# A change to a kernel

A Trainium2 kernel in raw Bass. Each change is traced through the code before it is run; then its result is given, and at the end why.

## The inputs

From the reference program:

~~~python
D_MODEL = 2048
BATCH = 1
SEQ = 256
DEPTH = 1
ATTN_WIDTH = D_MODEL // 2
HEAD_DIM_ATTN = 128
N_HEADS_ATTN = ATTN_WIDTH // HEAD_DIM_ATTN
DILATION_PATTERNS = ((128, 1), (512, 4), (2048, 16))
RET_WIDTH = D_MODEL // 2
N_HEADS_RET = 4
RET_V_DIM = RET_WIDTH // N_HEADS_RET
RET_QK_DIM = RET_V_DIM // 2
RET_CHUNK = 128
MIX_WIDTH = ATTN_WIDTH + RET_WIDTH
IN_SPLIT_SIZES = (ATTN_WIDTH, ATTN_WIDTH, ATTN_WIDTH, ATTN_WIDTH,
                  N_HEADS_RET * RET_QK_DIM, N_HEADS_RET * RET_QK_DIM, RET_WIDTH, RET_WIDTH)
IN_PROJ_WIDTH = sum(IN_SPLIT_SIZES)
IN_SPLIT_IDX = tuple(int(i) for i in np.cumsum(IN_SPLIT_SIZES)[:-1])
NORM_EPS = 1e-6
MASK_VALUE = -1e30
DEPTH_2 = 2
N_A = DEPTH_2 // 2
N_B = DEPTH_2 - N_A
A_QK_DIM = 128
A_V_DIM = 2 * A_QK_DIM
A_HEADS = D_MODEL // A_V_DIM
A_WIDTH = A_HEADS * A_V_DIM
B_HEAD_DIM = 128
B_HEADS = D_MODEL // B_HEAD_DIM
B_WIDTH = B_HEADS * B_HEAD_DIM
BLOCK = 128
NEG = -1e30
EPS = 1e-5
_drawn_inputs = setup_inputs
def setup_inputs(seed=0):
    out = dict(first_inputs(seed))
    for name, value in second_inputs(seed + 1).items():
        if name != "x":
            out[name + "_2"] = value
    return out
def setup_inputs(seed=0):
    import zlib
    import numpy as np
    out = dict(_drawn_inputs(seed))
    spreads = {}
    factors = {'norm_gain': 8.0,
     'b_ada': 3.62,
     'final_gain': 2.694,
     'b_mod_2': 5.839,
     'a_lam_k2_2': 8.0,
     'a_subln_g_2': 8.0,
     'kv_b_mod_2': 8.0}
    for name, (base, spread) in spreads.items():
        noise = np.random.default_rng([zlib.crc32(name.encode()), seed]).standard_normal(out[name].shape)
        drawn = base * np.exp(spread * noise) if base else spread * noise
        out[name] = __import__('jax').numpy.asarray(drawn.astype(out[name].dtype))
    for name, factor in factors.items():
        out[name] = (out[name] * factor).astype(out[name].dtype)
    return out
~~~

## The kernel

This version passes the check below. Parts that the changes do not touch are left out, as marked.

~~~python
import math
from contextlib import ExitStack
import numpy as np
import concourse.bass as bass
from concourse import mybir
F32 = mybir.dt.float32
F32R = mybir.dt.float32r
ALU = mybir.AluOpType
ACT = mybir.ActivationFunctionType
P = 128
D = 2048
SEQ = 256
TT = SEQ // P
KT = D // P
CHUNK = 512
STEP_KT = 2
STEPS = KT // STEP_KT
# ... lines 18 to 24 stand in the diff
RET_HEADS = 4
DIFF_HEADS = 8
FOX_HEADS = 16
# ... lines 28 to 45 left out
STEP_AT = [{h: s for s, h in enumerate(STEP_HALVES)}] + 2 * [{2 * s: s for s in range(1, 19)}]
# ... lines 47 to 75 left out
FRONT += [((q, kt), (q, kt + 1)) for q, kt in
          [(3, 0), (5, 0), (8, 0), (6, 0), (8, 2), (6, 2), (0, 2), (1, 2), (9, 0), (9, 2), (9, 4), (6, 4), (0, 4),
           (1, 4), (7, 0), (7, 2), (7, 4), (0, 6), (1, 6), (6, 6), (7, 6)]
          + [(q, kt) for q in (2, 4, 3, 5) for kt in (2, 4, 6)]
          + [(q, kt) for kt in (8, 10, 12, 14) for q in (2, 4, 3, 5)]
# ... lines 81 to 86 stand in the diff
LOW_AT.update({kt: ROW_AT[2 * kt + 1] + 2 for kt in range(8, KT)})
SHIFT_AT = {1: 3}
SHIFT_AT.update({kt: ROW_AT[2 * kt + 1] + (3 if kt < 8 else 2) for kt in range(2, KT)})
# ... lines 90 to 95 left out
WEIGHT_CHUNKS = sum(n for _, _, n, _ in WEIGHT_RUNS)
# ... lines 97 to 106 left out
def gemv_steps(pair):
    n = PAIR_TILES.get(pair, 0)
    first = HEAD_TILES + sum(k for p, k in PAIR_TILES.items() if p < pair)
    if pair == 4:
        return [(h, first + i) for i, h in enumerate((0, 1, 3, 4, 6, 9, 10))]
    begin, end = {3: (0, 16), 5: (0, 15), 8: (1, 9), 18: (1, 9), 22: (0, 7), 9: (6, 16), 19: (5, 16)}.get(pair, (1, 14))
    return [(begin + i * ((end - begin) / n), first + i) for i in range(n)]
def evac_at(pair):
    return 4 * (pair - sum(p < pair for p in UNIT_PAIRS))
def units_before(pair):
    return UNITS_OF_PAIR * sum(p < pair for p in UNIT_PAIRS)
# ... lines 118 to 123 left out
def rounds_at(pair, h):
# ... lines 125 to 127 left out
    if pair in TURN_ENDS and h == TURN_END_AT:
        return [(TURN_ENDS[pair], r) for r in range(GATED_ROUNDS, TURNS)]
# ... lines 130 to 195 left out
def two_blocks(nc, a, out):
# ... lines 197 to 217 left out
    HEAD_ROOTS = {key: n for n, key in enumerate(k for k in ROOTS if k[0] == "head")}
    ROOTS = {key: n for n, key in enumerate(ROOTS)}
    with ExitStack() as ctx:
# ... lines 221 to 224 left out
        def sem(name):
            return ctx.enter_context(nc.semaphore(name))
        resid = sb("resid", [P, TT, D])
        act_parts = sb("act_parts", [P, KT, 2, SEQ], F32R)
        act_hi, act_lo = act_parts[:, :, 0], act_parts[:, :, 1]
        with nc.sbuf_tensor("late_hi", [P, COVER - LEAD, STEP_KT, CHUNK], F32R) as late_hi, \
                nc.sbuf_tensor("rest_of_q_and_k", [P, (2 * TT - 1) * D], F32), \
                nc.sbuf_tensor("early_hi", [P, LEAD, STEP_KT, CHUNK], F32R) as early_hi:
            pass
        area = sb("area", [P, 3, TT, D])
        Q, K, V = 0, 1, 2
        heads = area[:].rearrange("p w t (u n) -> p w (t u) n", n=SEQ)
        w_hi = sb("w_hi", [P, LEAD, STEP_KT, CHUNK], F32R)
        with nc.sbuf_tensor("raw", [P, SLOTS, STEP_KT, CHUNK], F32) as raw:
            pass
        w_lo = sb("w_lo", [P, SLOTS, STEP_KT, CHUNK], F32R)
        gw = sb("gw", [P, GEMV_RING, D])
        c_act = sb("c_act", [P, D])
# ... lines 243 to 267 left out
        ident = sb("ident", [P, P])
# ... lines 269 to 275 left out
        side = sb("side", [P, 2, CHUNK])
        banks = [psum(f"bank{i}", [P, CHUNK]) for i in range(8)]
        acc_banks, t_bank, s_banks, o_bank = banks[0:4], banks[4], banks[5:7], banks[7]
        ident_landed = sem("ident_landed")
        vecs_landed = sem("vecs_landed")
        c_landed = [sem(f"c_landed{i}") for i in range(2)]
        decays_landed = sem("decays_landed")
# ... lines 283 to 291 stand in the diff
        hi_ready = sem("hi_ready")
        lo_ready = sem("lo_ready")
        half_used = sem("half_used")
# ... lines 295 to 302 left out
        head_kept = sem("head_kept")
# ... lines 304 to 310 left out
        gemv_used = sem("gemv_used")
# ... lines 312 to 324 left out
        unit_kept = sem("unit_kept")
        dve_chain = sem("dve_chain")
        consts_ready = sem("consts_ready")
# ... lines 328 to 333 stand in the diff
        sigmoid_to_dve = sem("sigmoid_to_dve")
        lam_products = sem("lam_products")
        lam_exped = sem("lam_exped")
# ... lines 337 to 351 left out
        def spare(n):
            return probs[:, n % 3 * CHUNK:(n % 3 + 1) * CHUNK]
# ... lines 354 to 359 left out
            if isinstance(value, int) and value <= 0:
                return
            eng.wait_ge(s, value)
# ... lines 363 to 368 stand in the diff
            return decay_table(h + 1) if h + 1 < RET_HEADS else side[:, 1]
        def q_cols(layer, u):
# ... lines 371 to 373 left out
        def k_src(layer, u, tt):
            if is_ret(layer, u):
                c = q_cols(layer, u) + HEAD
                return area[:, Q, tt, c:c + HEAD]
            return area[:, K, tt, u * HEAD:(u + 1) * HEAD]
# ... lines 379 to 388 left out
        def blocks(layer):
            return ((0, 256), (256, 512)) if layer == 0 else ((0, 128), (128, 384))
# ... lines 391 to 406 stand in the diff
        def part(q, tt):
            if q in (6, 7):
                return area[:, K, tt, 1024 + (q - 6) * CHUNK:1024 + (q - 5) * CHUNK]
            which, col = (V, 1024 + (q - 8) * CHUNK) if q >= 8 else (q // 2, q % 2 * CHUNK)
            return area[:, which, tt, col:col + CHUNK]
        def part_scale(q):
            return QK_SCALE if q in (0, 1, 7) else 1.0
        def turn_bank(m, r):
            return banks[4 + r % TURN_BANKS]
        def row_places(layer):
            return area[:, K, 1], area[:, Q, 1]
        def y_place(layer):
            return V if layer else Q
# ... lines 420 to 432 left out
        MOD_SRC = ([(a["t_ada"], D * i) for i in range(3)] + [(a["t_mod0"], D * i) for i in range(3)]
                   + [(a["t_kv_mod"], D * i) for i in range(2)] + [(a["t_mod1"], D * i) for i in range(3)])
        DECAY_LOADS, DECAY_LOADS_AT, BIAS_LOADS_AT = 4, 60, 56
        gate_rows = nc.dram_tensor("gate_rows", (3, D), F32, kind="Internal").ap()
        forget_sums = nc.dram_tensor("forget_sums", (FOX_HEADS, 384), F32, kind="Internal").ap()
# ... lines 438 to 446 stand in the diff
                            (side[:, 0], a["t_fwd"]), (side[:, 1], a["t_bwd"]))[n]
                sp.dma_start(dst, src).then_inc(decays_landed, 16)
            def load_step(row, j):
                sp.dma_start(raw[:, j % SLOTS].rearrange("p k n -> p (k n)"), w_steps[bass.ds(row, P), :]
# ... lines 451 to 457 stand in the diff
                load_step(k * P, k)
                if k == DECAY_LOADS_AT:
                    sp.wait_ge(head_lo, KT)
                if 0 <= k - DECAY_LOADS_AT < DECAY_LOADS:
                    decay_load(k - DECAY_LOADS_AT)
                if 0 <= k - BIAS_LOADS_AT < 2:
                    i = k - BIAS_LOADS_AT
                    sp.dma_start(bias[:, i], a["t_dil"][i]).then_inc(bias_first, 16)
            with sp.Fori(0, WEIGHT_CHUNKS) as i:
                for j in range(STEPS):
                    k = FRONT_STEPS + j
                    sp.wait_ge(half_used, i * STEPS + (k - SLOTS + 1))
                    load_step(i * (STEPS * P) + k * P, j)
            for n in range(2 * TT):
                tt, cols = n // 2, slice(n % 2 * D // 2, (n % 2 + 1) * D // 2)
                sp.wait_ge(resid_ready, 2 * TT + n + 1)
                sp.dma_start(out[0, tt * P:(tt + 1) * P, cols], resid[:, tt, cols]).then_inc(stored, 16)
            sp.wait_ge(stored, 16 * 2 * TT)
        @block.gpsimd
        def _(pool):
# ... lines 478 to 485 stand in the diff
                b, k = mod_at(g)
                src, row = MOD_SRC[b]
                pool.dma_start(dst, src[row + k * P:row + (k + 1) * P].rearrange("p (t n) -> p t n", t=TT)
                               ).then_inc(landed, 16)
                if b - 1 in GATES and k == GEMV_RING - 1:
# ... lines 491 to 495 left out
            def inverse_root(key):
# ... lines 497 to 503 left out
                elif key[0] == "x":
                    pool.wait_ge(consts_ready, 1)
                    pool.wait_ge(x_squared, TT)
                    nc.gpsimd.tensor_scalar(mean_sq[:], square_sums[:], 1.0 / D, NORM_EPS,
# ... lines 508 to 523 left out
            def loads_after(pair):
                steps = gemv_steps(pair)
                for h in range(PAIR_STEPS):
                    if steps_of(pair, h):
                        layer, s = steps_of(pair, h)
                        if root_at(layer, s) is not None:
                            inverse_root(("head", layer, root_at(layer, s)))
                    for i, (at, g) in enumerate(steps):
                        if h <= at < h + 1 and g + GEMV_RING < MODS * KT:
                            if pair in NORM_PAIR and i == max(len(steps) - GEMV_RING, 0):
                                inverse_root(("norm", NORM_PAIR.index(pair), 0))
                                pool.wait_ge(raw_landed[LEAD - 1], 16 * (2 * pair + 3))
                            load(g + GEMV_RING)
                    if steps_of(pair, h):
                        layer, s = steps_of(pair, h)
                        if layer == 2 and 2 <= s + 1 < UNITS[2]:
                            mask_row(s + 1)
# ... lines 541 to 551 stand in the diff
                loads_after(p)
                if p == max(PAIR_TILES):
                    store_gate(2)
                if p in NORM_PAIR:
                    inverse_root(("norm", NORM_PAIR.index(p), 1))
                if p == PAIRS - 1:
                    for tt in range(TT):
                        inverse_root(("norm", 2, tt))
# ... lines 560 to 576 stand in the diff
                        held = in_bank_before(n, q, later)
                        if held and held[1]:
                            pe.wait_ge(evacuated, 2 * (CLOSED[1].index(held[0]) + 1))
# ... lines 580 to 582 left out
                for i, (q, kt) in enumerate(FRONT[n]):
# ... lines 584 to 588 left out
                    for tt in range(TT):
                        dst = banks[2 * bank_of(q, later) + tt][:]
                        hi = act_hi[:, kt, tt * P:(tt + 1) * P]
                        lo = act_lo[:, kt, tt * P:(tt + 1) * P]
                        nc.tensor.matmul(dst, hi, w_hi[:, n % LEAD, i], start=(kt == first), stop=False)
                        nc.tensor.matmul(dst, hi, w_lo[:, n % SLOTS, i], start=False, stop=False)
                        last = nc.tensor.matmul(dst, lo, w_hi[:, n % LEAD, i], start=False, stop=(kt == stop - 1))
                last.then_inc(half_used, 1)
            def turn_round(m, src, r):
                wait(pe, turned_lo, TURNS * (m - 1) + (r - TURN_BANKS + 1 if r >= TURN_BANKS else 0))
                bank = turn_bank(m, r)
                for k in range(2):
                    for tt in range(TT):
                        kt = 2 * r + k
                        last = nc.tensor.transpose(bank[:, k * SEQ + tt * P:k * SEQ + (tt + 1) * P],
                                                   src[:, tt, kt * P:(kt + 1) * P], ident[:])
# ... lines 605 to 616 left out
            def unit_half(p, h):
# ... lines 618 to 625 left out
                for k in range(UNIT_KT):
                    kt = UNIT_KT * a + k
                    cols = slice(k * P, (k + 1) * P)
                    if kt == 0:
                        nc.tensor.matmul(bank[:], hi[:, cols], act_parts[:, kt].rearrange("p b t -> p (b t)"),
                                         start=True, stop=False)
                    last = nc.tensor.matmul(bank[:, 0:SEQ], lo[:, cols], act_hi[:, kt], start=False, stop=False)
                    if kt:
                        last = nc.tensor.matmul(bank[:], hi[:, cols], act_parts[:, kt].rearrange("p b t -> p (b t)"),
# ... lines 635 to 641 left out
            def tile_products(c, j, k, tt, w=None):
                kt = STEP_KT * j + k
                w = w_hi[:, j % LEAD] if w is None else w
                dst = acc_banks[2 * c + tt][:]
                hi = act_hi[:, kt, tt * P:(tt + 1) * P]
                lo = act_lo[:, kt, tt * P:(tt + 1) * P]
                nc.tensor.matmul(dst, hi, w[:, k], start=(kt == 0), stop=False)
                nc.tensor.matmul(dst, hi, w_lo[:, j % SLOTS, k], start=False, stop=False)
                return nc.tensor.matmul(dst, lo, w[:, k], start=False, stop=(kt == KT - 1))
# ... lines 651 to 686 left out
            def tile_round(m, i):
                tt, q = TILE_ROUNDS[i]
                wait(pe, turned_lo, TURNS * (m - 1) + (i - TURN_BANKS + 1 if i >= TURN_BANKS else 0))
                for k in range(4):
                    kt = 4 * q + k
                    last = nc.tensor.transpose(turn_bank(m, i)[:, k * P:(k + 1) * P],
                                               resid[:, tt, kt * P:(kt + 1) * P], ident[:])
                last.then_inc(turned, 1)
            def normed_pair(m, layer):
                p = TURN_PAIR[m]
                done = TURNS * (m - 1)
# ... lines 698 to 733 left out
                for h in range(COVER, PAIR_STEPS):
                    if h < STEPS:
                        pe.wait_ge(turned_hi, done + TURNS)
                        pe.wait_ge(turned_lo, done + TURNS)
                    half(p, h)
            def turn_rounds(p, h):
                for m, r in rounds_at(p, h):
# ... lines 741 to 751 left out
                    pe.wait_ge(gated, 8 * layer + TT * (2 * r * P // CHUNK + 1))
                    turn_round(m, area[:, y_place(layer)], r)
            def begun_pair(p):
                m = TURN_PAIR.index(p)
                for h in range(PAIR_STEPS):
                    if p in UNIT_PAIRS and h in (0, 2):
                        pe.wait_ge(turned_hi, TURNS * (m - 1) + (h + 2) * TURNS // 4)
                        pe.wait_ge(turned_lo, TURNS * (m - 1) + (h + 2) * TURNS // 4)
                    elif p not in UNIT_PAIRS and h < STEPS:
                        pe.wait_ge(turned_hi, TURNS * (m - 1) + h + 1)
                        pe.wait_ge(turned_lo, TURNS * (m - 1) + h + 1)
# ... lines 763 to 782 left out
            def scores_step(layer, s):
                units, u0 = UNITS[layer], UNIT0[layer]
                if layer == 0 and s < units:
# ... lines 786 to 789 left out
                    for tt in range(TT):
                        nc.tensor.transpose(t_bank[:, tt * P:(tt + 1) * P], area[:, Q, tt, c:c + HEAD], ident[:])
                    for tt in range(TT):
                        last = nc.tensor.transpose(t_bank[:, SEQ + tt * P:SEQ + (tt + 1) * P],
                                                   k_src(layer, u, tt), ident[:])
                    last.then_inc(t_ready, 1)
                if 0 <= s - 1 < units:
# ... lines 797 to 800 left out
                    else:
                        pe.wait_ge(unit_kept, FIRST_Q_UNIT[layer] + u + 1)
                        q, k = heads[:, Q, u], heads[:, K, u]
# ... lines 804 to 809 left out
                    else:
                        for tt, (c0, c1) in enumerate(blocks(layer)):
# ... lines 812 to 814 left out
            def values_step(layer, s):
                units, u0, o0 = UNITS[layer], UNIT0[layer], OUT0[layer]
                if has_probs(layer, s - 2):
# ... lines 818 to 824 left out
                    for tt, (c0, c1) in enumerate(blocks(layer)):
                        for j in range((c1 - c0) // P):
                            at = j * SEQ + tt * P if layer == 0 else (tt if j == 0 else 2) * P
                            last = nc.tensor.transpose(t_bank[:, at:at + P], src[:, c0 + j * P:c0 + (j + 1) * P],
                                                       ident[:])
                    last.then_inc(t_ready, 1)
                if 0 <= s - 3 < units and out_of(layer, s - 3) is not None:
# ... lines 832 to 845 left out
                    for tt in range(TT):
                        keys = TT if layer == 0 else tt + 1
                        for j in range(keys):
                            at = j * SEQ + tt * P if layer == 0 else (tt if j == 0 else 2) * P
                            last = nc.tensor.matmul(o_bank[:, tt * w:(tt + 1) * w], pt[:, at:at + P],
                                                    area[:, V, j, c:c + w], start=(j == 0), stop=(j == keys - 1))
                    last.then_inc(weighed, 1)
            def forget_scores():
                pe.wait_ge(forget_split, 2)
                pe.wait_ge(t_free, T[("forget_rows",)])
                dst = t_bank[0:FOX_HEADS, 0:SEQ]
                for kt in range(KT):
                    nc.tensor.matmul(dst, wf_hi[:, kt], act_hi[:, kt], start=(kt == 0), stop=False)
                    nc.tensor.matmul(dst, wf_lo[:, kt], act_hi[:, kt], start=False, stop=False)
                    last = nc.tensor.matmul(dst, wf_hi[:, kt], act_lo[:, kt], start=False, stop=(kt == KT - 1))
                last.then_inc(t_ready, 1)
            def forget_turn():
                pe.wait_ge(forget_copied, 1)
                pe.wait_ge(t_free, T[("forget",)])
                for tt in range(TT):
                    last = nc.tensor.transpose(t_bank[:, tt * FOX_HEADS:(tt + 1) * FOX_HEADS],
                                               side[0:FOX_HEADS, 0, tt * P:(tt + 1) * P],
                                               ident[0:FOX_HEADS, 0:FOX_HEADS])
# ... lines 869 to 904 left out
            attention_pair(26)
            begun_pair(27)
# ... lines 907 to 913 stand in the diff
                act.wait_ge(raw_landed[j % SLOTS], landed)
                wait(act, half_used, half + (1 - LEAD))
# ... lines 916 to 920 left out
            def decay_powers(n):
# ... lines 922 to 925 left out
                nc.scalar.activation(decay_table(n), side[:, 0], ACT.Exp, scale=decay[:, n:n + 1])
                nc.scalar.activation(decay_other(n), side[:, 1], ACT.Exp,
# ... lines 928 to 934 left out
            def silu_gate(layer):
                def copy_out(i, p0, c):
                    if p0 == GATE_PAIR[0]:
                        act.wait_ge(decay_used, RET_HEADS)
                    for tt in range(TT):
                        wait(act, gated, i * 4 + (8 * layer + 4 * (p0 - GATE_PAIR[layer]) + 2 * c + tt - 1))
                        nc.scalar.activation(side[:, tt], acc_banks[2 * c + tt][:], ACT.Silu).then_inc(evacuated, 1)
                return copy_out
            def split_early(p, h):
                act.wait_ge(raw_landed[h], 16 * (2 * p + 1))
                nc.scalar.copy(early_hi[:, h], raw[:, h]).then_inc(hi_ready, 1)
            def split_late(p, n):
                act.wait_ge(raw_landed[COVER + n], 16 * (2 * p + 2))
                nc.scalar.copy(late_hi[:, n], raw[:, COVER + n]).then_inc(hi_ready, 1)
            def square_chunk(n):
                act.wait_ge(summed, TT * (n + 1))
                for tt in range(TT):
                    wait(act, chunk_squared, TT * n + tt)
                    nc.scalar.activation(probs_t[:, 0], resid[:, tt, n * CHUNK:(n + 1) * CHUNK], ACT.Square,
                                         accum_out=chunk_squares[:, tt, n:n + 1]).then_inc(chunk_squared, 1)
            def tile_round(m, n, i, shift):
                tt, q = TILE_ROUNDS[i]
                layer = n - 1
                if i in BY_HALVES:
                    for n2 in range(2):
                        act.wait_ge(tile_shifted, 2 * (len(BY_HALVES) * layer + BY_HALVES.index(i)) + n2 + 1)
                        kt = 4 * q + 2 * n2
                        nc.scalar.copy(act_hi[:, kt:kt + 2, tt * P:(tt + 1) * P],
                                       side[:, tt, n2 * SEQ:(n2 + 1) * SEQ].rearrange("p (k t) -> p k t", k=2)
                                       ).then_inc(turned_hi if n2 else first_hi, 1)
                    return
                act.wait_ge(turned, TURNS * (m - 1) + i + 1)
                act_at = BY_ACT.index(i)
                if act_at >= 3:
                    act.wait_ge(turned_lo, TURNS * (m - 1) + BY_ACT[act_at - 3] + 1)
# ... lines 970 to 979 left out
            def turn_tiles(m, n, shift):
                act.wait_ge(scales_ready, n)
                def split(j):
                    k = PAIR_STEPS * TURN_PAIR[m] + j
                    act.wait_ge(raw_landed[j], 16 * (k // SLOTS + 1))
# ... lines 985 to 1000 left out
            def last_pair(p):
                for h in range(STEPS - LEAD):
                    chunk_halves(0, 2, 2 * p, [h + LEAD])
                for j in range(STEPS):
                    act.wait_ge(raw_landed[j], 16 * (2 * p + 2))
# ... lines 1006 to 1066 left out
            def plain_round(m, r):
                act.wait_ge(turned, TURNS * (m - 1) + r + 1)
                nc.scalar.copy(act_hi[:, 2 * r:2 * r + 2], banks[4 + r % TURN_BANKS][:].rearrange(
                    "p (k t) -> p k t", k=2)).then_inc(turned_hi, 1)
            def turn_round(m, n, r, shift):
                act.wait_ge(turned, TURNS * (m - 1) + r + 1)
# ... lines 1073 to 1078 left out
            def gate_rows_of(layer):
                act.wait_ge(weighed, OUT0[layer] + OUTS[layer])
                act.wait_ge(gate_stored, 16 * (layer + 1))
                act.dma_start(area[:, K, 0], row_of(gate_rows[layer])).then_inc(gate_landed, 16)
            def norm_rows(layer):
                gain, shift = row_places(layer)
                act.wait_ge(weighed, OUT0[layer] + OUTS[layer])
                act.dma_start(gain, row_of(a["final_gain"] if layer == 0 else a["ln_g_2"][layer - 1])
                              ).then_inc(rows_landed, 16)
                if layer:
                    act.dma_start(shift, row_of(a["ln_b_2"][layer - 1])).then_inc(rows_landed, 16)
# ... lines 1090 to 1096 left out
            def exp_step(layer, s):
                units, u0, o0 = UNITS[layer], UNIT0[layer], OUT0[layer]
                if 0 <= s - 1 < units and not is_ret(layer, s - 1):
# ... lines 1100 to 1106 left out
                    for tt, (c0, c1) in enumerate(blocks(layer)):
# ... lines 1108 to 1140 left out
            def load_row(u):
                act.wait_ge(forget_stored, 32)
                act.dma_start(forget_bias(u), row_of(forget_sums[u])).then_inc(row_landed[u % 2], 16)
            def sigmoid_exp(n, cols):
                act.wait_ge(sigmoid_to_act, 2 * n + 1)
                nc.scalar.activation(ls[:, 2, 0:cols], ls[:, 1, 0:cols], ACT.Exp).then_inc(sigmoid_to_dve, 1)
            def sigmoid_ln(n, cols):
                act.wait_ge(sigmoid_to_act, 2 * n + 2)
                nc.scalar.activation(ls[:, 4, 0:cols], ls[:, 3, 0:cols], ACT.Ln).then_inc(sigmoid_to_dve, 1)
            def lambda_loads():
                act.wait_ge(turned_lo, TURNS * 2)
                for n, name in enumerate(("a_lam_q1_2", "a_lam_q2_2", "a_lam_k1_2", "a_lam_k2_2")):
                    act.dma_start(probs[:, n * HEAD:(n + 1) * HEAD], row_of(a[name][0])).then_inc(lambda_landed, 16)
                act.dma_start(subln[:], row_of(a["a_subln_g_2"][0])).then_inc(lambda_landed, 16)
            def forget_loads():
                act.wait_ge(weighed, OUT0[1] + OUTS[1])
                act.dma_start(w_forget.rearrange("p k n -> p (k n)"), a["t_forget"]).then_inc(forget_landed, 16)
                act.dma_start(b_forget[:], row_of(a["kv_b_f_2"])).then_inc(forget_landed, 16)
                act.dma_start(neg_upto[:], a["t_neg_upto"]).then_inc(forget_landed, 16)
            def silu_of_c(n):
# ... lines 1161 to 1174 stand in the diff
                                     scale=scale, bias=shift).then_inc(head_hi, 1)
                wait(act, head_lo, kt - 1)
                nc.scalar.activation(side[:, kt % 2, 0:SEQ].rearrange("p (t n) -> p t n", t=TT), src, ACT.Identity,
                                     scale=scale, bias=shift).then_inc(head_shifted, 1)
            def head_step(n):
                split_high(n, n, 16 * (n // SLOTS + 1))
# ... lines 1181 to 1199 stand in the diff
            def front():
                for m in range(2, FRONT_STEPS + LEAD):
                    n = m - LEAD
# ... lines 1203 to 1208 left out
                    head_step(m)
# ... lines 1210 to 1212 left out
                    if at == C_AT:
                        silu_of_c(2)
# ... lines 1215 to 1219 left out
            def keep_at(which, first, scale=1.0, col=0):
                return keep(lambda i, p0, c, tt: area[:, which, tt, bass.ds(
                    i * (2 * CHUNK) + (col + (2 * (p0 - first) + c) * CHUNK), CHUNK)], scale)
# ... lines 1223 to 1231 left out
            pair(0, 9, keep_at(V, 9))
            pair(0, 10, keep_at(V, 9))
# ... lines 1234 to 1247 left out
            pair(0, 19, keep_at(V, 19))
            pair(0, 20, None)
            pair(0, 21, None)
            pair(0, 22, keep_at(V, 21))
# ... lines 1252 to 1262 left out
        def _(dve):
# ... lines 1264 to 1286 left out
            def gemv_step(g):
                b, k = mod_at(g)
                w, landed, count = gemv_slot(g)
                dve.wait_ge(silu_ready, 1 if b <= ADA_GATE else 2)
                dve.wait_ge(landed, count)
                nc.vector.tensor_tensor_reduce(out=w, in0=w, in1=c_act[:].rearrange("p (t n) -> p t n", t=TT),
                                               scale=1.0, scalar=0.0, op0=ALU.mult,
                                               op1=ALU.add, accum_out=products[:, b, k:k + 1]
                                               ).then_inc(gemv_used, 1)
            def head_finish(kt):
                dve.wait_ge(gemv_used, 2 * kt + 2)
# ... lines 1298 to 1305 left out
            def head_low(kt):
                dve.wait_ge(head_hi, kt + 1)
                dve.wait_ge(head_shifted, kt + 1)
# ... lines 1309 to 1315 stand in the diff
                dve.wait_ge(root_ready, 1)
                nc.vector.tensor_scalar(area[:, Q, 1], resid[:, 1], rstd[:, 1:2], None, ALU.mult
                                        ).then_inc(xhat_ready, 1)
# ... lines 1319 to 1328 left out
            def add_part(n):
                for q in closed_at(n, 1):
                    dve.wait_ge(half_used, n + 1)
                    dve.wait_ge(parted, 2 * (CLOSED[0].index(q) + 1))
                    for tt in range(TT):
                        dst, bank = part(q, tt), banks[2 * bank_of(q, 1) + tt][:]
                        first = part(q, tt)
                        if q in (6, 7):
                            dst = ret_qk[:, tt, q - 6]
                            first, bank = (a.rearrange("p (h e) -> p h e", e=HEAD) for a in (first, bank))
                        nc.vector.scalar_tensor_tensor(out=dst, in0=bank, scalar=part_scale(q), in1=first,
# ... lines 1340 to 1370 left out
            def finish_mod(b):
                dve.wait_ge(gemv_used, KT * (b + 1))
                nc.vector.tensor_tensor(mod[:, b], products[:, b], vecs[:, VEC_BIAS + KT * b:VEC_BIAS + KT * (b + 1)],
                                        ALU.add).then_inc(mod_ready, 1)
            def gate_y(layer):
                heads = ((4, 8, 10, 12), (2, 4, 6, 8), (4, 8, 12, 16))[layer]
                def take(i, p0, c):
                    p1 = p0 - GATE_PAIR[layer]
                    dve.wait_ge(finished, OUT0[layer] + heads[2 * p1 + c])
                    for tt in range(TT):
                        y = area[:, y_place(layer), tt, bass.ds(i * (2 * CHUNK) + (2 * p1 + c) * CHUNK, CHUNK)]
                        dve.wait_ge(evacuated, evac_at(p0) + 2 * c + tt + 1)
                        nc.vector.tensor_tensor(y, y, side[:, tt], ALU.mult).then_inc(gated, 1)
# ... lines 1384 to 1389 left out
            def chunk_cols(layer, p0, c):
                n = 2 * (p0 - OUT_PAIR[layer]) + c
                return slice(n * CHUNK, (n + 1) * CHUNK)
            def gate_chunk(layer, p0, c):
                dve.wait_ge(half_used, PAIR_STEPS * p0 + STEPS * (c + 1))
                dve.wait_ge(gate_landed, 16 * (layer + 1))
                for tt in range(TT):
                    nc.vector.tensor_tensor(side[:, tt], acc_banks[2 * c + tt][:],
                                            area[:, K, 0, chunk_cols(layer, p0, c)], ALU.mult).then_inc(evacuated, 1)
            def sum_chunk(layer, p0, c):
                n = 2 * (p0 - OUT_PAIR[layer]) + c
                cols = chunk_cols(layer, p0, c)
                for tt in range(TT):
                    x = resid[:, tt, cols]
                    dve.wait_ge(evacuated, evac_at(p0) + 2 * c + tt + 1)
                    nc.vector.scalar_tensor_tensor(out=x, in0=x, scalar=DN_ALPHA if layer else 1.0, in1=side[:, tt],
# ... lines 1406 to 1408 left out
                for tt in range(TT):
                    dve.wait_ge(summed, 8 * layer + 2 * n + tt + 1)
                    nc.vector.bn_stats(stats[:, tt, n], resid[:, tt, cols]).then_inc(measured, 1)
            def last_pair(p0):
                c = 1
                first_col = slice(D - 2 * CHUNK, D - CHUNK)
# ... lines 1415 to 1425 left out
                for tt in range(TT):
                    nc.vector.tensor_tensor(side[:, tt], acc_banks[tt][:], area[:, K, 0, first_col], ALU.mult
                                            ).then_inc(evacuated, 1)
                low(LEAD + 1)
                for tt in range(TT):
                    dve.wait_ge(evacuated, base + tt + 1)
                    nc.vector.scalar_tensor_tensor(out=resid[:, tt, first_col], in0=resid[:, tt, first_col],
                                                   scalar=DN_ALPHA, in1=side[:, tt], op0=ALU.mult, op1=ALU.add
                                                   ).then_inc(summed, 1)
                low(LEAD + 2)
                for tt in range(TT):
                    dve.wait_ge(summed, 8 * 2 + 4 + tt + 1)
                    nc.vector.bn_stats(stats[:, tt, 2], resid[:, tt, first_col]).then_inc(measured, 1)
                low(LEAD + 3)
                gain, shift = row_places(2)
                half_row = [slice(n * D // 2, (n + 1) * D // 2) for n in range(2)]
                cols = slice(D - CHUNK, D)
                for tt in range(TT):
# ... lines 1444 to 1447 left out
                    nc.vector.tensor_tensor(side[:, tt], acc_banks[2 * c + tt][:], area[:, K, 0, cols], ALU.mult
                                            ).then_inc(evacuated, 1)
                    dve.wait_ge(evacuated, evac_at(p0) + 2 * c + tt + 1)
                    nc.vector.scalar_tensor_tensor(out=resid[:, tt, cols], in0=resid[:, tt, cols], scalar=DN_ALPHA,
                                                   in1=side[:, tt], op0=ALU.mult, op1=ALU.add).then_inc(summed, 1)
                    dve.wait_ge(summed, 8 * 2 + 6 + tt + 1)
                    nc.vector.bn_stats(stats[:, tt, 3], resid[:, tt, cols]).then_inc(measured, 1)
# ... lines 1455 to 1459 left out
                    for x in half_row:
                        nc.vector.scalar_tensor_tensor(out=resid[:, tt, x], in0=resid[:, tt, x],
# ... lines 1462 to 1464 left out
                    for n, x in enumerate(half_row):
                        dve.wait_ge(normed, 4 * TT + 2 * tt + n + 1)
                        nc.vector.scalar_tensor_tensor(out=resid[:, tt, x], in0=resid[:, tt, x],
                                                       scalar=rstd[:, tt:tt + 1], in1=shift[:, x],
                                                       op0=ALU.mult, op1=ALU.add).then_inc(resid_ready, 1)
            def pair(p, take=None):
                gemv = gemv_steps(p)
                for h in range(PAIR_STEPS):
# ... lines 1473 to 1501 left out
                    if (p, h) == (FORGET_PAIR, FORGET_COPY):
                        dve.wait_ge(t_ready, T[("forget_rows",)] + 1)
                        for n, used in enumerate((forget_copied, t_free)):
                            cols = slice(n * P, (n + 1) * P)
# ... lines 1506 to 1541 left out
            def turn_round(m, n, r, shift):
                dve.wait_ge(turned_hi, TURNS * (m - 1) + r + 1)
# ... lines 1544 to 1558 left out
            def plain_round(m, r):
                dve.wait_ge(turned_hi, TURNS * (m - 1) + r + 1)
# ... lines 1561 to 1568 left out
            def norm_pair_end(layer, m, n, shift, scale):
                p0 = NORM_PAIR[layer]
                cols = slice(D - CHUNK, D)
# ... lines 1572 to 1581 left out
                def sum_tile(tt):
                    dve.wait_ge(evacuated, evac_at(p0) + 2 + tt + 1)
                    nc.vector.scalar_tensor_tensor(out=x[:, tt], in0=x[:, tt], scalar=DN_ALPHA if layer else 1.0,
                                                   in1=side[:, tt], op0=ALU.mult, op1=ALU.add).then_inc(summed, 1)
# ... lines 1586 to 1613 left out
                def shift_halves(i):
                    tt, q = TILE_ROUNDS[i]
                    dve.wait_ge(turned, TURNS * (m - 1) + i + 1)
# ... lines 1617 to 1624 left out
                def low_halves(i):
# ... lines 1626 to 1631 left out
                    dve.wait_ge(turned_hi, TURNS * (m - 1) + i + 1)
# ... lines 1633 to 1635 left out
                def low_round(i):
                    tt, q = TILE_ROUNDS[i]
                    dve.wait_ge(turned_hi, TURNS * (m - 1) + i + 1)
# ... lines 1639 to 1861 left out
        for i, (q, kt) in enumerate(units):
# ... lines 1863 to 1900 left out
~~~

## The check

Each version is built for the chip and then run in the instruction-level simulator with its race detector on. The run must end, and the outputs must be finite and agree with the reference within bounds. A version can fail by a data race, a semaphore race, a deadlock, NaN or inf, wrong values, a read of memory that it has not written, or a refusal by the build. The simulator fills memory that was never written with NaN and refuses most reads of bytes that still belong to an earlier tile. The race detector takes semaphore waits and drains, with what follows from them, as order. Queue order serves between TensorE's matmuls and transposes, except in the row-tile case below; on another engine it does not order a compute instruction's write after an earlier compute instruction's read, whatever the distance. It also counts as data races, when nothing orders them, two engines on one PSUM bank and 32-partition quadrant, reads included; two matmuls from different row tiles of one tiling mode into one bank and quadrant; and two Pool instructions in which different Q7 cores both read or both write the same 16 partitions, the cores being counted from each operand's start partition. A wait on an engine's compute instruction covers its earlier compute instructions. Most reads of SBUF or PSUM bytes last written under another tensor's name are refused, padding included.

## Change 1, to the kernel above

~~~diff
--- before.py
+++ after.py
@@ -18,7 +18,6 @@
 SLOTS = 8
 LEAD = 4
 GEMV_RING = 3
-HEAD_RING = 4
 TURN_BANKS = 4
 TURNS = KT // 2
 DIL_HEADS = 8
@@ -81,6 +80,7 @@
           + [(q, kt) for q in (0, 1, 8, 9, 6, 7) for kt in range(PARTED[q], KT, 2)]]
 FRONT_STEPS = len(FRONT)
 HEAD_LEAD, LEAD_STEPS = 6, 24
+WARM_FIRST, WARM_SECOND = 32, 12
 ROW_AT = {4: 4, 5: 5, 6: 6, 7: 7, 8: 9, 9: 10, 10: 12, 11: 13, 12: 15, 13: 16, 14: 18, 15: 20}
 ROW_AT.update({g: 22 + int((g - 16) * 1.65) for g in range(16, HEAD_TILES)})
 LOW_AT = {1: 2, 2: 6, 3: 8, 4: 12, 5: 14, 6: 18, 7: 21}
@@ -283,9 +283,10 @@
         lambda_landed = sem("lambda_landed")
         forget_landed = sem("forget_landed")
         bias_first = sem("bias_first")
+        x_begun = sem("x_begun")
         x_landed = [sem(f"x_landed{tt}") for tt in range(TT)]
         raw_landed = [sem(f"raw_landed{i}") for i in range(SLOTS)]
-        gw_landed = [sem(f"gw_landed{i}") for i in range(HEAD_RING)]
+        gw_landed = [sem(f"gw_landed{i}") for i in range(GEMV_RING)]
         rows_landed = sem("rows_landed")
         bias_landed = [sem(f"bias_landed{i}") for i in range(2)]
         stored = sem("stored")
@@ -328,6 +329,8 @@
         forget_split = sem("forget_split")
         forget_copied = sem("forget_copied")
         silu_ready = sem("silu_ready")
+        ones_ready = sem("ones_ready")
+        c_spread = sem("c_spread")
         xhat_ready = sem("xhat_ready")
         scales_ready = sem("scales_ready")
         sigmoid_to_act = sem("sigmoid_to_act")
@@ -363,6 +366,7 @@
         def forget_bias(u):
             return bias[:].rearrange("p a n -> p (a n)")[:, u % 2 * 384:(u % 2 + 1) * 384]
         diagonal = bias[:, 1, CHUNK - P:CHUNK]
+        c_row, ones = area[0:1, V, 0], side[0:1, 0, 0:P]
         def decay_table(h):
             return area[:, K, h // 2, 1024 + (h % 2) * 512:1024 + (h % 2) * 512 + 512]
         def decay_other(h):
@@ -391,16 +395,10 @@
         def row_of(v):
             return v.rearrange("(a n) -> a n", a=1).broadcast_to([P, v.shape[0]])
         def row_slot(g):
-            return g % HEAD_RING if g < 3 * HEAD_RING else g % GEMV_RING
-        def row_before(g):
-            return next((f for f in range(g - 1, -1, -1) if row_slot(f) == row_slot(g)), None)
+            return g % GEMV_RING
         def gemv_slot(g):
             i = row_slot(g)
-            if i < GEMV_RING:
-                dst = gw[:, i].rearrange("p (t n) -> p t n", t=TT)
-            else:
-                dst = area[:, (K, V)[i - GEMV_RING], :, 1024:2048]
-            return dst, gw_landed[i], 16 * sum(row_slot(f) == i for f in range(g + 1))
+            return gw[:, i].rearrange("p (t n) -> p t n", t=TT), gw_landed[i], 16 * (g // GEMV_RING + 1)
         def mod_at(g):
             return (g % 2, g // 2) if g < HEAD_TILES else (g // KT, g % KT)
         ret_qk = area[:, Q, :, 1024:2048].rearrange("p t (h c e) -> p t c h e", c=2, e=HEAD)
@@ -438,9 +436,12 @@
         block = ctx.enter_context(nc.Block())
         @block.sync
         def _(sp):
-            sp.dma_start(resid[:, 1], a["x"][0, P:2 * P]).then_inc(x_landed[1], 16)
-            sp.dma_start(c_act[:], row_of(a["c"][0])).then_inc(c_landed[0], 16)
+            sp.dma_start(c_row, a["c"]).then_inc(c_landed[0], 16)
+            for n in range(2):
+                cols = slice(n * D // 2, (n + 1) * D // 2)
+                sp.dma_start(resid[:, 1, cols], a["x"][0, P:2 * P, cols]).then_inc(x_landed[1], 16)
             sp.dma_start(vecs[:], a["t_vecs"]).then_inc(vecs_landed, 16)
+            sp.wait_ge(x_landed[1], 32)
             def decay_load(n):
                 dst, src = ((decay[:, 0:4], row_of(a["ret_decay_logit_f"][0])),
                             (decay[:, 4:8], row_of(a["ret_decay_logit_b"][0])),
@@ -451,7 +452,7 @@
                              ).then_inc(raw_landed[j % SLOTS], 16)
             for k in range(FRONT_STEPS):
                 if k == 2:
-                    sp.wait_ge(gw_landed[1], 16)
+                    sp.wait_ge(gw_landed[2], 16)
                 if k < LEAD_STEPS:
                     wait(sp, lo_ready, k - HEAD_LEAD + 1)
                 wait(sp, half_used, k - SLOTS + 1)
@@ -478,8 +479,8 @@
             pool.memset(minus_half[:], -0.5).then_inc(consts_ready, 1)
             def load(g):
                 dst, landed, _ = gemv_slot(g)
-                if row_before(g) is not None:
-                    pool.wait_ge(gemv_used, row_before(g) + 1)
+                if g >= GEMV_RING:
+                    pool.wait_ge(gemv_used, g - GEMV_RING + 1)
                 if g == 3 * KT + GEMV_RING - 1:
                     pool.wait_ge(gemv_used, 3 * KT)
                     pool.dma_start(c_act[:], row_of(a["c_2"][0])).then_inc(c_landed[1], 16)
@@ -541,11 +542,11 @@
                 if pair == ATTENTION_PAIR[2] - 1:
                     mask_row(0)
                     mask_row(1)
-            pool.wait_ge(x_landed[0], 16)
+            pool.wait_ge(x_begun, 16)
             load(0)
             load(1)
             inverse_root(("x",))
-            pool.wait_ge(raw_landed[1], 16)
+            pool.wait_ge(raw_landed[0], 16)
             for g in range(2, HEAD_TILES + GEMV_RING):
                 load(g)
             for p in range(FIRST_PAIR, PAIRS):
@@ -560,17 +561,30 @@
         @block.tensor
         def _(pe):
             def head():
+                pe.wait_ge(ones_ready, 1)
+                pe.wait_ge(c_landed[0], 16)
+                for n in range(4):
+                    nc.tensor.matmul(banks[4 + n][:], ones, c_row[:, n * CHUNK:(n + 1) * CHUNK], start=True, stop=True
+                                     ).then_inc(c_spread, 1)
                 pe.wait_ge(ident_landed, 16)
+                for n in range(WARM_FIRST):
+                    nc.tensor.transpose(banks[0][:, 0:P], ident[:], ident[:])
                 pe.wait_ge(xhat_ready, TT)
                 for r in range(TURNS):
+                    if r == 4:
+                        pe.wait_ge(silu_ready, 1)
                     for tt in range(TT):
                         for k in range(2):
                             kt = 2 * r + k
                             last = nc.tensor.transpose(banks[r][:, (2 * tt + k) * P:(2 * tt + k + 1) * P],
                                                        area[:, Q, tt, kt * P:(kt + 1) * P], ident[:])
                     last.then_inc(head_turned, 1)
-                pe.wait_ge(head_kept, TURNS)
+                pe.wait_ge(head_kept, 1)
+                for n in range(WARM_SECOND):
+                    nc.tensor.transpose(banks[0][:, 0:P], ident[:], ident[:])
             def front_step(n):
+                if n < 2:
+                    pe.wait_ge(head_kept, 4 * (n + 1))
                 for q, kt in FRONT[n]:
                     later = later_part(q, kt)
                     if kt == (PARTED[q] if later else 0):
@@ -907,7 +921,9 @@
             last_pair(PAIRS - 1)
         @block.scalar
         def _(act):
-            act.dma_start(resid[:, 0], a["x"][0, 0:P]).then_inc(x_landed[0], 16)
+            for n, landed in enumerate((x_begun, x_landed[0])):
+                cols = slice(n * D // 2, (n + 1) * D // 2)
+                act.dma_start(resid[:, 0, cols], a["x"][0, 0:P, cols]).then_inc(landed, 16)
             act.dma_start(ident[:], a["t_ident"]).then_inc(ident_landed, 16)
             def split_high(half, j, landed):
                 b = j % LEAD
@@ -1161,14 +1177,22 @@
                 act.wait_ge(c_landed[n - 1], 16)
                 nc.scalar.activation(c_act[:], c_act[:], ACT.Silu).then_inc(silu_ready, 1)
             def head_x():
+                def spread_silu(n):
+                    act.wait_ge(c_spread, n + 1)
+                    return nc.scalar.activation(c_act[:, n * CHUNK:(n + 1) * CHUNK], banks[4 + n][:], ACT.Silu)
+                spread_silu(0)
+                spread_silu(1)
+                act.wait_ge(x_begun, 16)
                 act.wait_ge(x_landed[0], 16)
                 nc.scalar.activation(area[:, Q, 0], resid[:, 0], ACT.Square,
                                      accum_out=square_sums[:, 0:1]).then_inc(x_squared, 1)
-                silu_of_c(1)
+                spread_silu(2)
+                spread_silu(3).then_inc(silu_ready, 1)
                 act.wait_ge(root_ready, 1)
                 nc.scalar.activation(area[:, Q, 0], resid[:, 0], ACT.Copy, scale=rstd[:, 0:1]).then_inc(xhat_ready, 1)
             def head_kt(kt):
                 act.wait_ge(head_scaled, kt + 1)
+                act.wait_ge(head_kept, kt // 2 + 1)
                 src = area[:, Q, :, kt * P:(kt + 1) * P]
                 scale, shift = scales[:, 0, kt:kt + 1], mod[:, ADA_SHIFT, kt:kt + 1]
                 nc.scalar.activation(act_hi[:, kt].rearrange("p (t n) -> p t n", t=TT), src, ACT.Identity,
@@ -1181,19 +1205,20 @@
             act.wait_ge(consts_ready, 1)
             nc.scalar.activation(lam[:, 7:8], minus_half[:, 0:1], ACT.Silu)
             head_x()
-            head_step(0)
-            head_step(1)
-            for r in range(TURNS):
+            def head_keep(r):
                 act.wait_ge(head_turned, r + 1)
                 nc.scalar.copy(area[:, Q, :, 2 * r * P:2 * (r + 1) * P],
                                banks[r][:].rearrange("p (t n) -> p t n", t=TT)).then_inc(head_kept, 1)
-            act.wait_ge(head_kept, TURNS)
+            head_step(0)
+            for r in range(6):
+                head_keep(r)
             head_kt(0)
+            for r in range(6, TURNS):
+                head_keep(r)
+            head_step(1)
             def keep_part(n):
                 for q in closed_at(n, 0):
                     act.wait_ge(half_used, n + 1)
-                    if q == 6:
-                        act.wait_ge(gemv_used, 3 * HEAD_RING)
                     for tt in range(TT):
                         nc.scalar.activation(part(q, tt), banks[2 * bank_of(q, 0) + tt][:], ACT.Copy,
                                              scale=part_scale(q)).then_inc(parted, 1)
@@ -1309,7 +1334,8 @@
                 nc.vector.tensor_tensor(act_lo[:, kt], side[:, kt % 2, 0:SEQ], act_hi[:, kt].bitcast(F32),
                                         ALU.subtract).then_inc(head_lo, 1)
             def head():
-                dve.wait_ge(x_landed[1], 16)
+                nc.vector.memset(ones, 1.0).then_inc(ones_ready, 1)
+                dve.wait_ge(x_landed[1], 32)
                 nc.vector.tensor_tensor_reduce(out=area[:, Q, 1], in0=resid[:, 1], in1=resid[:, 1], scale=1.0,
                                                scalar=0.0, op0=ALU.mult, op1=ALU.add,
                                                accum_out=square_sums[:, 1:2]).then_inc(x_squared, 1)
~~~

### Trace

1. Hunks in order.
 - `HEAD_RING` goes; `WARM_FIRST, WARM_SECOND = 32, 12` come.
 - New semaphores are `x_begun`, `ones_ready` and `c_spread`; `gw_landed` shrinks from 4 to 3.
 - `c_row` is `area[0:1, V, 0]` and `ones` is `side[0:1, 0, 0:P]`.
 - `row_slot`, `gemv_slot` and `load` use a ring of 3.
 - SP loads `c_row` and the halves of `resid[:, 1]`, waits for 32, and at k=2 waits on `gw_landed[2]`.
 - Pool waits on `x_begun` and `raw_landed[0]`.
 - PE broadcasts c into banks 4 to 7, adds dummy transposes into bank 0, and replaces the wait for `head_kept` 8 by 1, then 4 and 8.
 - ACT loads `resid[:, 0]` in halves, takes Silu from PSUM, interleaves `head_keep` with `head_step` and `head_kt(0)`, and drops the wait for q=6.
 - DVE does a memset of `ones` and waits for 32.

2. The broadcast of c. `sp.dma_start(c_row, a["c"])` moves one row of 2048 floats; `pe.wait_ge(c_landed[0], 16)` covers it. `ones` is 128 floats on partition 0, written by DVE, covered by `ones_ready` 1. Each matmul has a stationary operand [1,128], a moving operand [1,512] and an fp32 output of 128 x 512, one 2 KiB bank. Contraction over one partition gives 1.0 * c on all 128 rows. Both operands are in SBUF and the output is in PSUM, so they are legal. `start=True` makes each write overwrite, whatever bits were left in the bank, as the Trainium skill's PSUM page states.

3. Readers of banks 4 to 7. `spread_silu(n)` waits for `c_spread` n+1 and writes `c_act` columns 512n to 512n+511. While ACT reads bank 4, PE may write bank 5, a different bank. The fourth activation increments `silu_ready`; the check's rule makes that cover the earlier three. DVE waits for `silu_ready` 1 before `gemv_step(0)`, so all 2048 columns are present. PE waits for `silu_ready` 1 at r=4, so `banks[4]` is overwritten after the read. That wait also separates the one-row matmuls from the 128-row transposes in a bank, so nothing rests on queue order across row tiles.

4. Do later writes catch `ones` or `c_row` still being read? The first ACT write to `side[:, 0]` is in `head_kt(0)`, after ACT waited for `c_spread` 4, the completion of all PE reads. Writes to `area[:, V, ...]` by `keep_part` come later on ACT, behind the same wait. Closed.

5. The halves of x. ACT waits for `x_begun` 16 and `x_landed[0]` 16, each incremented by one DMA, before `Square` reads all of `resid[:, 0]`. Two DMAs share `x_landed[1]`, total 32. Could an intermediate 16 mislead a waiter? The Trainium skill's DMA page warns that an intermediate value names no bytes; both printed waits ask for the full 32. Closed.

6. Ring of 3. g=0, 1, 2 use slots 0, 1, 2. g=3 waits for `gemv_used` 1, slot 0, count 32. g=16 waits for 14, slot 1, count 96. For g=47, the wait is 45, slot 2, count 256. Each load follows the consumption of the slot's previous row, whose DVE wait saw the previous count, so increments on one semaphore do not mix. At g = 50 the load of `c_2` still waits for 48. The old fourth slot lay in `area[:, K, :, 1024:2048]`; no gemv row is there now, so the q=6 wait protects nothing. No printed line still names `HEAD_RING` or `row_before`.

7. Start-up cycle? SP issues k=0 and 1, then waits for `gw_landed[2]`, needing Pool's `load(2)`. Pool needs `x_begun`, then `x_squared` 2, then `raw_landed[0]` 16. ACT's square needs `c_spread` 2; PE needs `c_landed[0]` and DVE's first instruction. None needs SP's k=2. `raw_landed[0]` cannot get its second increment, at k=8, until SP has passed k=2, hence after Pool's wait. Closed.

8. Head transposes. PE writes bank 0 with 32 dummy transposes after `ident_landed`; no other engine has touched bank 0. Round r reads `area[:, Q]` columns 256r to 256r+255 and increments `head_turned`; `head_keep(r)` overwrites exactly those. For r=0, 5 and 7, the wait is 1, 6 and 8, so PE has finished reading. The second dummy group waits for `head_kept` 1, after ACT's read of bank 0. Bank 0 then receives front matmuls in PE order with full-height operands; the kt=0 matmul has `start` set.

9. Front step 0 with only `head_kept` 4: can it write bank 4 or 5 while ACT reads it? `bank_of` and `FRONT[0]` are left out. The step needs `act_hi` for kt 0, made by `head_kt(0)`, which ACT issues after `head_keep(0..5)`. A wait on that chain covers these six. Banks 6 and 7 would be exposed only if step 0 used them; the printed wait of 4 points to banks 0 to 3. Step 1 waits for 8, freeing all.

10. `head_kt(0)` reads columns 0 to 127 of both tiles; its new wait is `head_kept` 1, the producer. For kt=2 the wait is 2, and for kt=15 it is 8. The removed ACT wait for 8 is therefore replaced read by read.

11. `head_step(1)` now follows `head_kt(0)`, which waits for `head_scaled` 1. Would DVE wait for the high part of step 1 before `head_finish(0)`? Then both would stop. `head_finish(0)` itself needs `gemv_used` 2, with rows 0 and 1 loaded early. The DVE order around it is left out, so this stays a modest risk without printed support.

12. `head_kt(0)` writes `side` and DVE's low part waits for `head_hi` and `head_shifted`; unchanged. Three semaphores are added and one is removed, a small growth.

13. Weighing: no printed line leads to a failure. The riskiest new access is the head transpose into banks 4 to 7 after ACT's Silu reads, closed by `pe.wait_ge(silu_ready, 1)` at r=4. The remaining doubts are the unseen bank of step 0 and the unseen DVE order. The forecast is a pass.

Verdict before the run: it passes the check (chance of passing: 79 in 100).

### Result

The version passed the check. It also gave the right result on a Trainium2 chip.

## Why change 1 passed

A near version failed with a semaphore race:

~~~text
SemaphoreRace: Pool (I-339) waits for semaphore $108 x_landed0 >= 16, which can be met by Activation (I-8659) (incremented it to 16) and also by Activation (I-8660) (incremented it to 32): on hardware the wait may pass after either.
~~~

From that version to this one (the hunks that bear on the fault; 3 others are left out):

~~~diff
--- before.py
+++ after.py
@@ -285,7 +284,8 @@
         forget_landed = sem("forget_landed")
         bias_first = sem("bias_first")
+        x_begun = sem("x_begun")
         x_landed = [sem(f"x_landed{tt}") for tt in range(TT)]
         raw_landed = [sem(f"raw_landed{i}") for i in range(SLOTS)]
-        gw_landed = [sem(f"gw_landed{i}") for i in range(HEAD_RING)]
+        gw_landed = [sem(f"gw_landed{i}") for i in range(GEMV_RING)]
         rows_landed = sem("rows_landed")
         bias_landed = [sem(f"bias_landed{i}") for i in range(2)]
@@ -549,5 +543,5 @@
                     mask_row(0)
                     mask_row(1)
-            pool.wait_ge(x_landed[0], 16)
+            pool.wait_ge(x_begun, 16)
             load(0)
             load(1)
@@ -928,7 +922,7 @@
         @block.scalar
         def _(act):
-            for n in range(2):
+            for n, landed in enumerate((x_begun, x_landed[0])):
                 cols = slice(n * D // 2, (n + 1) * D // 2)
-                act.dma_start(resid[:, 0, cols], a["x"][0, 0:P, cols]).then_inc(x_landed[0], 16)
+                act.dma_start(resid[:, 0, cols], a["x"][0, 0:P, cols]).then_inc(landed, 16)
             act.dma_start(ident[:], a["t_ident"]).then_inc(ident_landed, 16)
             def split_high(half, j, landed):
@@ -1189,5 +1183,6 @@
                 spread_silu(0)
                 spread_silu(1)
-                act.wait_ge(x_landed[0], 32)
+                act.wait_ge(x_begun, 16)
+                act.wait_ge(x_landed[0], 16)
                 nc.scalar.activation(area[:, Q, 0], resid[:, 0], ACT.Square,
                                      accum_out=square_sums[:, 0:1]).then_inc(x_squared, 1)
~~~

The start of the kernel loads `resid[:, 0]` in two halves, and two engines are involved. Activation issues both DMAs, Pool paces its first row loads on the first half, and Activation's `Square` needs both.

The near version gave both DMAs the semaphore `x_landed[0]`. The message names the pair. Pool I-339 waits for `x_landed0 >= 16`, which I-8659 (to 16) or I-8660 (to 32) can meet. The rule in the message is that a wait which different increments can meet is a race, when the increment that it does not count is ordered neither after the wait nor after the increments that it counts. The DMA skill page gives the physical side: two DMAs in flight run on engines that finish independently, so parts of both can make up 16.

Here `enumerate((x_begun, x_landed[0]))` gives each half its own semaphore. `pool.wait_ge(x_begun, 16)` can be met by the first DMA alone. `act.wait_ge(x_begun, 16)` followed by `act.wait_ge(x_landed[0], 16)` covers all 2048 columns before `Square`.

The two DMAs into `resid[:, 1]` still share `x_landed[1]`, but both printed waits ask for 32, the full total.

Pool's wait only paces its row loads, first `load(0)` and `load(1)`, which write `gw`, so the near version's early pass would likely spoil no data. Its chip behaviour is not run.

The trace in hindsight. The forecast was right. Step 5 decided it: "each incremented by one DMA" for the halves of tile 0, and the full 32 on `x_landed[1]`. Step 7 took up Pool's wait on `x_begun`, but only for a cycle, and step 13 ranked the banks 4 to 7 reuse above the semaphore split. The ring counts in step 6 recount correctly: g=16 gives slot 1, wait 14, count 96; g=47 gives slot 2, wait 45, count 256.

Steps 9 and 11 rested on left-out lines: `bank_of`, `FRONT[0]` and the DVE order around `head_finish`. Step 9's "points to banks 0 to 3" was a guess. The pass settles both doubts for the simulated run: no race on those banks and no deadlock was reported. The separate chip run gave the right result.

To carry over. When one DMA is split into two on the same semaphore, recheck every wait on it: a wait for the first half's count can be met by either when the second's increment is ordered neither after the first's nor after the wait, so in that case give the halves separate semaphores or wait only for the full total.
